# A change to a kernel

A Trainium2 kernel in raw Bass. Each change is traced through the code before it is run; then its result is given, and at the end why.

## The inputs

From the reference program:

~~~python
D_MODEL = 1024
BATCH = 1
SEQ = 128
DEPTH = 1
DEC_BATCH = 1
DEC_SEQ = 512
PAST_LEN = 256
GRID_W = 64
D_MIX = D_MODEL
N_MIXERS = 4
D_GROUP = D_MIX // N_MIXERS
MLSTM_HEADS = 4
MLSTM_DH = D_GROUP // MLSTM_HEADS
MLSTM_CHUNK = 64
GMLP_GROUPS = 4
GMLP_CHUNK = 128
GMLP_DG = D_GROUP // GMLP_GROUPS
POOL_WINDOWS = (2, 4, 8, 16)
POOL_DG = D_GROUP // len(POOL_WINDOWS)
CONV_W = 3
D_FF = 2816
FFN_CONV_W = 3
N_MOD = 6
N_GATE_COLS = 4 * MLSTM_HEADS
D_IN = 4 * D_GROUP + N_GATE_COLS + 2 * D_GROUP + D_GROUP + 3 * D_GROUP
EPS = 1e-6
POS_BASE = 10000.0
kernel_name = "hybrid_mlstm_gmlp_pool_conv_dit_step"
_drawn_inputs = setup_inputs
def setup_inputs(seed: int = 0) -> dict:
    key = jax.random.key(seed)
    ks = jax.random.split(key, 24)
    nrm = lambda k, s: jax.random.normal(k, s, jnp.float32)
    H = MLSTM_HEADS
    fg_base = jnp.linspace(3.0, 6.0, H, dtype=jnp.float32)
    zero_h = jnp.zeros((H,), jnp.float32)
    gate_base = jnp.stack([zero_h, fg_base, zero_h, fg_base], axis=0)
    return {
        "x_prompt": nrm(ks[0], (BATCH, SEQ, D_MODEL)),
        "x_sample": nrm(ks[1], (DEC_BATCH, DEC_SEQ, D_MODEL)),
        "state_C": 0.1 * nrm(ks[2], (DEC_BATCH, DEPTH, 2, H, MLSTM_DH, MLSTM_DH)),
        "state_n": 0.1 * nrm(ks[3], (DEC_BATCH, DEPTH, 2, H, MLSTM_DH)),
        "state_m": 0.5 * nrm(ks[4], (DEC_BATCH, DEPTH, 2, H)),
        "c": nrm(ks[5], (DEC_BATCH, D_MODEL)),
        "c_ctx": nrm(ks[6], (D_MODEL,)),
        "norm_g": 1.0 + 0.1 * nrm(ks[7], (DEPTH, 4, D_MODEL)),
        "ada_w": 0.5 * D_MODEL ** -0.5 * nrm(ks[8], (DEPTH, D_MODEL, N_MOD * D_MODEL)),
        "ada_b": 0.02 * nrm(ks[9], (DEPTH, N_MOD * D_MODEL)),
        "w_in": D_MODEL ** -0.5 * nrm(ks[10], (DEPTH, D_MODEL, D_IN)),
        "gate_b": gate_base[None] + 0.1 * nrm(ks[11], (DEPTH, 4, H)),
        "gmlp_ws": GMLP_CHUNK ** -0.5 * nrm(ks[12], (DEPTH, GMLP_GROUPS, GMLP_CHUNK, GMLP_CHUNK)),
        "gmlp_b": 1.0 + 0.1 * nrm(ks[13], (DEPTH, GMLP_GROUPS, GMLP_CHUNK)),
        "pool_w": POOL_DG ** -0.5 * nrm(ks[14], (DEPTH, len(POOL_WINDOWS), POOL_DG, POOL_DG)),
        "pool_scale": 1.0 + 0.1 * nrm(ks[15], (DEPTH, D_GROUP)),
        "conv_w": CONV_W ** -0.5 * nrm(ks[16], (DEPTH, CONV_W, D_GROUP)),
        "w_out": D_MIX ** -0.5 * nrm(ks[17], (DEPTH, D_MIX, D_MODEL)),
        "ffn_up": D_MODEL ** -0.5 * nrm(ks[18], (DEPTH, D_MODEL, 2 * D_FF)),
        "ffn_conv": FFN_CONV_W ** -0.5 * nrm(ks[19], (DEPTH, FFN_CONV_W, 2 * D_FF)),
        "ffn_down": D_FF ** -0.5 * nrm(ks[20], (DEPTH, D_FF, D_MODEL)),
    }
def setup_inputs(seed=0):
    import zlib
    import numpy as np
    out = dict(_drawn_inputs(seed))
    spreads = {}
    factors = {'state_C': 8.0, 'state_n': 5.874, 'state_m': 8.0, 'gmlp_b': 5.192, 'pool_scale': 6.499}
    for name, (base, spread) in spreads.items():
        noise = np.random.default_rng([zlib.crc32(name.encode()), seed]).standard_normal(out[name].shape)
        drawn = base * np.exp(spread * noise) if base else spread * noise
        out[name] = __import__('jax').numpy.asarray(drawn.astype(out[name].dtype))
    for name, factor in factors.items():
        out[name] = (out[name] * factor).astype(out[name].dtype)
    return out
~~~

## The kernel

This version passes the check below. Parts that the changes do not touch are left out, as marked.

~~~python
from contextlib import ExitStack
import concourse.bass as bass
from concourse import mybir
F32 = mybir.dt.float32
F32R = mybir.dt.float32r
BF16 = mybir.dt.bfloat16
ALU = mybir.AluOpType
ACT = mybir.ActivationFunctionType
P = 128
D = 1024
KC = D // P
TILES = 5
TOK = TILES * P
CTX = P
HALF = TOK // 2
HEADS, DH = 4, 64
DG = 256
D_FF = 2816
FT = D_FF // P
EPS = 1e-6
NEG = -1e30
SLOT = 4 * (DG + 16)
RING = 4
AHEAD = 3
Q0, K0, V0, O0, G0, GU0, GV0, PZ0, CB0, CC0, CX0 = 0, 256, 512, 768, 1024, 1040, 1296, 1552, 1808, 2064, 2320
# ... lines 26 to 42 stand in the diff
MUNITS = [(0, 0), (0, 1), (1, 0), (2, 0), (3, 0), (4, 0), (4, 1), (3, 1), (2, 1), (1, 1)]
OUT_ORDER = [6, 2, 7, 3, 4, 5, 0, 1]
PASS_TILES = [(0, 1, 2), (3, 4)]
# ... lines 46 to 53 left out
PLAN_DOWN = ([("ada", 11), ("k", 0, 0), ("k", 0, 1), ("p2", 11)] + [("k", 0, n) for n in range(2, FT)]
             + [("k", 1, 0), ("epi", 0), ("k", 1, 1), ("epi", 1), ("k", 1, 2), ("epi", 2)]
             + [("k", 1, n) for n in range(3, FT)] + [("epi", 3), ("epi", 4)])
def plan_units():
    units, upto = [], {}
    done_v = done_gv = False
    for s in PLAN:
# ... lines 61 to 67 stand in the diff
            units += [("vg", 0), ("vg", 1)]
            done_v = True
        elif s[0] == "gv" and not done_gv:
            units += [("gv", 0), ("gv", 1)]
            done_gv = True
        upto[s] = len(units)
# ... lines 74 to 88 left out
def plan_pairs(loops):
    readers = {"v": 2, "gf": 2, "ct": 2, "tr": 2}
    nfilled, ndrained, out = [0] * 4, [0] * 4, {}
    def use(key, pair, n):
        out[key] = (pair, nfilled[pair] + 1, ndrained[pair], ndrained[pair] + n)
        nfilled[pair] += 1
# ... lines 95 to 101 stand in the diff
            continue
        use(s, turn % 2, readers.get(s[0], 1))
        turn += 1
# ... lines 105 to 117 left out
def hybrid_trunk_layer(nc, x_prompt, x_sample, state_C, state_n, state_m, c, c_ctx, norm_g, ada_w, ada_b, w_in,
                       gate_b, gmlp_ws, gmlp_b, pool_w, pool_scale, conv_w, w_out, ffn_up, ffn_conv, ffn_down,
                       pos_row, pos_col, pool_edge, y_prompt, y_sample, new_C, new_n, new_m):
    LOOPS = 2 * FT // RING
    assert LOOPS * RING == 2 * FT
    UNITS, UPTO, UP0 = plan_units()
    assert UP0 % RING == 0
    USE = plan_pairs(LOOPS)
# ... lines 126 to 132 stand in the diff
    up_v = ffn_up[0].rearrange("(c p) n -> p c n", p=P)
    down_v = ffn_down[0].rearrange("(c p) n -> p c n", p=P)
    x_tile = [x_prompt[0]] + [x_sample[0, P * i:P * i + P, :] for i in range(TILES - 1)]
    y_tile = [y_prompt[0]] + [y_sample[0, P * i:P * i + P, :] for i in range(TILES - 1)]
    with ExitStack() as ctx:
# ... lines 138 to 146 left out
        def sb(name, shape, dt=F32):
            t, end = at(name, shape, dt, place["at"])
            place["at"] = (end + 31) // 32 * 32
            return t
        def sem(name):
            return ctx.enter_context(nc.semaphore(name))
        Hhi = sb("Hhi", [P, KC, TOK], F32R)
        Hlo = sb("Hlo", [P, KC, TOK], F32R)
        GATE = sb("GATE", [P, 2, D])
        RAW = sb("RAW", [P, RING, SLOT])
# ... lines 157 to 164 stand in the diff
        BCOL = sb("BCOL", [P, 6 * KC])
        SCOL = sb("SCOL", [P, 44])
        FW = sb("FW", [P, 3, 2 * FT])
        AMOD = sb("AMOD", [P, 2, 2, KC])
# ... lines 169 to 174 stand in the diff
        Y = sb("Y", [P, KC, TOK])
        QK = sb("QK", [P, 4, TOK])
        KT = sb("KT", [P, TILES, DG])
        V = sb("V", [P, TILES, DG])
        GV = sb("GV", [P, TILES, DG])
        WST = sb("WST", [P, 4, P])
        HA = sb("HA", [P, 2, TOK])
# ... lines 182 to 189 left out
        CST = sb("CST", [P, 2, 2, 2, P])
# ... lines 191 to 204 left out
        CND = sb("CND", [P, 2, KC])
        base = {}
# ... lines 207 to 212 left out
        POSC, _ = at("POSC", [P, 512], F32, base["QK"])
        POSR, _ = at("POSR", [P, 4, 512], F32, base["QK"] + 2048)
        XN, _ = at("XN", [P, 2, D], F32, base["KT"])
        SMALL, _ = at("SMALL", [44, P], F32, base["GV"])
        BROWS, _ = at("BROWS", [48, P], F32, base["GV"] + 512)
        FROWS, _ = at("FROWS", [44, 3, P], F32, base["GV"] + 1024)
        BSB, _ = at("BSB", [P, 2, P], F32, bg_at)
        CSO, _ = at("CSO", [P, 2, 2, DH], F32, base["Y"])
        BIG1, _ = at("BIG1", [36, TOK - CTX], F32, base["SA"] + 3072)
        WS, _ = at("WS", [P, 4, P], F32, base["GV"] + 2560)
        XS, _ = at("XS", [P, 2, D], F32, base["HA"])
        G2, _ = at("G2", [P, TILES, 2, 64], F32, base["SBb"])
        TMP, _ = at("TMP", [P, TOK], F32, base["SCb"])
# ... lines 226 to 230 left out
        ASLO, _ = at("ASLO", [P, 3, 392], F32R, r3)
# ... lines 232 to 240 left out
        raw_in = [sem(f"raw_in{i}") for i in range(RING)]
        hi_split, lo_split = sem("hi_split"), sem("lo_split")
        ada_used, chunk_used = sem("ada_used"), sem("chunk_used")
        filled = [sem(f"filled{i}") for i in range(4)]
        drained = [sem(f"drained{i}") for i in range(4)]
        consts_in, pool_in = sem("consts_in"), sem("pool_in")
        pos_in, pos_again = sem("pos_in"), sem("pos_again")
# ... lines 248 to 254 stand in the diff
        softplus, rows_ready = sem("softplus"), sem("rows_ready")
        psQ_even, psQ_full = sem("psQ_even"), sem("psQ_full")
        psM_full, psW_full = sem("psM_full"), sem("psW_full")
        psN_full, psC_full = sem("psN_full"), sem("psC_full")
        xe_ready, e_ready, we_ready = sem("xe_ready"), sem("e_ready"), sem("we_ready")
        s_ready, qw_ready, kw_ready = sem("s_ready"), sem("qw_ready"), sem("kw_ready")
        n_read, c_read, states_out = sem("n_read"), sem("c_read"), sem("states_out")
        pads_zero, conv_done, pooled = sem("pads_zero"), sem("conv_done"), sem("pooled")
        y_made, bg_in, bg_used = sem("y_made"), sem("bg_in"), sem("bg_used")
        x2_in, act_hi, act_lo = sem("x2_in"), sem("act_hi"), sem("act_lo")
        y_sq, y_root, x2_new = sem("y_sq"), sem("y_root"), sem("x2_new")
        n_sq, n_root, n_xn, n_lo = sem("n_sq"), sem("n_root"), sem("n_xn"), sem("n_lo")
        up_free, silu_out, ff_out, y_out = sem("up_free"), sem("silu_out"), sem("ff_out"), sem("y_out")
# ... lines 268 to 276 left out
        def cols(g):
            return slice(P * g, P * g + P)
        def wait_filled(eng, key):
            eng.wait_ge(filled[USE[key][0]], USE[key][1])
            return PAIR[USE[key][0]]
        def wait_free(eng, key):
            if USE[key][2]:
                eng.wait_ge(drained[USE[key][0]], USE[key][2])
            return PAIR[USE[key][0]]
        def wait_first_reader(eng, key):
            eng.wait_ge(drained[USE[key][0]], USE[key][2] + 1)
        def wait_copied(eng, key):
            eng.wait_ge(drained[USE[key][0]], USE[key][3])
        def raw_count(n):
            return 16 * sum(2 if UNITS[m][0] == "vg" else 1 for m in range(n % RING, n + 1, RING))
# ... lines 292 to 298 stand in the diff
        def slot_before(n):
            m = n - RING
            while m >= 0 and not is_split(m):
# ... lines 302 to 368 left out
        def _(sp):
            def source(u):
                if u[0] == "ada":
# ... lines 372 to 378 stand in the diff
                    q = u[1]
                    return [(0, 4, DG, win_v[:, 4 * q:4 * q + 4, V0:V0 + DG]),
# ... lines 381 to 383 left out
                return [(0, 1, D, (wout_v if u[0] == "out" else down_v)[:, u[1]:u[1] + 1, :])]
            def wait_raw(n):
                m = n - RING
# ... lines 387 to 393 stand in the diff
                slot = RAW[:, n % RING, :]
                for o, a, b, src in source(UNITS[n]):
                    if UNITS[n][0] == "vg":
# ... lines 397 to 399 left out
                    sp.dma_start(dst, src).then_inc(raw_in[n % RING], 16)
            consts = [(BROWS[:, :], ada_b[0].rearrange("(b n) -> b n", n=P)),
# ... lines 402 to 417 left out
            for s in range(RING):
                wait_raw(UP0 + s)
            with sp.Fori(0, LOOPS) as i:
                for s in range(RING):
                    sp.wait_ge(hi_split, i * RING + (splits_to[UP0] + s - RING + 1))
                    sp.wait_ge(lo_split, i * RING + (splits_to[UP0] + s - RING + 1))
                    col = i * (2 * P) + ((s // 2) * P + (s % 2) * D_FF)
                    sp.dma_start(RAW[:, s, 0:D].rearrange("p (a b) -> p a b", a=KC),
                                 up_v[:, :, bass.ds(col, P)]).then_inc(raw_in[s], 16)
# ... lines 427 to 432 left out
            sp.wait_ge(states_out, 16 * 8)
        @block.gpsimd
        def _(pool):
            made = [0]
            def make(ins):
                made[0] += 1
                ins.then_inc(pool_made, 1)
                pool.wait_ge(pool_made, made[0])
            make(pool.memset(IDENT[:, :], 0.0))
            make(pool.affine_select(out=IDENT[:, :], in_=IDENT[:, :], compare_op=ALU.not_equal, fill=1.0, base=0,
                                    pattern=[[-1, P]], channel_multiplier=1))
            make(pool.memset(ONES[:, :], 1.0))
            make(pool.memset(EPSC[:, :], EPS))
# ... lines 446 to 451 stand in the diff
            make(pool.affine_select(out=MASK[:, 1, :], in_=MASK[:, 1, :], compare_op=ALU.is_ge, fill=NEG, base=0,
                                    pattern=[[-1, P]], channel_multiplier=1))
            for d in range(2):
                for h in range(HEADS):
                    o = DH * (h % 2)
# ... lines 457 to 466 left out
            for d in range(2):
                pool.dma_start(M0[32 * d:32 * d + 4, :], state_m[0, 0, d].unsqueeze(1)).then_inc(pool_in, 16)
                for h in range(HEADS):
                    o = DH * (h % 2)
                    pool.dma_start(CST[o:o + DH, d, h // 2, 0, o:o + DH], state_C[0, 0, d, h]).then_inc(pool_in, 16)
            for w in range(4):
                o = DH * (w % 2)
                pool.dma_start(PWB[o:o + DH, w // 2, o:o + DH], pool_w[0, w]).then_inc(pool_in, 16)
# ... lines 475 to 484 left out
            wait_copied(pool, ("kt", 0))
            wait_copied(pool, ("kt", 1))
# ... lines 487 to 494 left out
            pool.wait_ge(y_made, 2)
            for g in range(TILES):
                pool.dma_start(X2[:, g, :], x_tile[g]).then_inc(x2_in, 16)
            for n in range(2):
                pool.dma_start(POSC[64 * n:64 * n + 64, :], pos_col).then_inc(pos_again, 16)
                pool.dma_start(POSR[64 * n:64 * n + 64, :, :], pos_row[n].partition_broadcast(64)).then_inc(pos_again, 16)
# ... lines 501 to 503 left out
        def _(act):
            n_link = [0]
            def link(ins):
                n_link[0] += 1
                ins.then_inc(alink, 1)
                act.wait_ge(alink, n_link[0])
            def load_x(g):
                act.dma_start(XS[:, g % 2, :], x_tile[g]).then_inc(x_in[g % 2], 16)
            act.dma_start(CND[:, 0, :], c_ctx.rearrange("(p c) -> p c", c=KC)).then_inc(cond_in, 16)
# ... lines 513 to 523 stand in the diff
                    u = split[0]
                    split[0] += 1
                    if not is_split(u):
                        continue
                    act.wait_ge(raw_in[u % RING], raw_count(u))
# ... lines 529 to 548 stand in the diff
            def modulate(k):
                scaled_copy(Y[:, k, 0:CTX], Y[:, k, 0:CTX], 0, 0, k)
# ... lines 551 to 557 stand in the diff
                        act.wait_ge(x_normed, TILES)
                    act.activation(QK[:, i, :].rearrange("p (h n) -> p h n", h=2), halves(t), ACT.Copy,
                                   scale=DH ** -0.5 if kind == "k" else 1.0).then_inc(drained[USE[s][0]], 1)
                elif kind == "v":
                    t = wait_filled(act, s)
                    g0, g1 = 2 * n, min(2 * n + 2, TILES)
                    act.activation(V[:, g0:g1, :], t[:, :].rearrange("p (g n) -> p g n", g=2)[:, 0:g1 - g0, 0:DG],
                                   ACT.Copy).then_inc(drained[USE[s][0]], 1)
                elif kind == "gi":
                    t = wait_filled(act, s)
                    act.activation(AR[:, :], t[0:64, 0:TOK], ACT.Copy).then_inc(drained[USE[s][0]], 1)
                elif kind == "gf":
                    t = wait_filled(act, s)
                    act.activation(LF[:, :], t[0:64, 0:TOK], ACT.Abs).then_inc(drained[USE[s][0]], 1)
                    wait_first_reader(act, s)
                    link(act.activation(LF[:, :], LF[:, :], ACT.Exp, scale=-1.0))
                    act.activation(LF[:, :], LF[:, :], ACT.Ln, bias=ONES[0:64, 0:1]).then_inc(softplus, 1)
                elif kind in ("kt", "gv"):
                    t = wait_filled(act, s)
                    g0, g1 = (0, 4) if n == 0 else (4, 5)
                    act.activation((KT if kind == "kt" else GV)[:, g0:g1, :],
                                   t[:, 0:DG * (g1 - g0)].rearrange("p (g n) -> p g n", n=DG),
                                   ACT.Copy).then_inc(drained[USE[s][0]], 1)
                elif kind == "ct":
                    t = wait_filled(act, s)
                    act.activation(COLS[:, :, 1, :], t[:, 0:TOK].rearrange("p (g k n) -> p g k n", g=TILES, k=2)[:, :, 1, :],
                                   ACT.Exp).then_inc(drained[USE[s][0]], 1)
# ... lines 585 to 614 left out
                elif kind == "pl":
                    t = wait_filled(act, s)
                    for a, b, o in ((0, CTX, 0), (512, 1024, CTX)):
                        last = act.activation(Y[:, 4 + n, o:o + b - a], t[:, a:b], ACT.Copy,
                                              scale=SCOL[:, 38 + n:39 + n])
# ... lines 620 to 655 left out
            def epilogue(stage, g):
# ... lines 657 to 661 left out
                act.activation(STAT[:, i, 1, g:g + 1], STAT[:, i, 0, g:g + 1], ACT.Sqrt, bias=EPSC[:, :],
                               scale=1.0 / D).then_inc(y_root, 1)
            for at_, s in enumerate(PLAN_OUT, len(PLAN)):
# ... lines 665 to 669 left out
                elif s[0] == "nrm":
# ... lines 671 to 675 left out
                    act.activation(STAT[:, 2, 1, g:g + 1], STAT[:, 2, 0, g:g + 1], ACT.Sqrt, bias=EPSC[:, :],
                                   scale=1.0 / D).then_inc(n_root, 1)
# ... lines 678 to 685 left out
            with act.Fori(0, LOOPS) as i:
                for s in range(RING):
# ... lines 688 to 691 left out
                    act.activation(WHI[:, u % RING, 0:D], RAW[:, u % RING, 0:D], ACT.Copy).then_inc(hi_split, 1)
                    pair, f, _, _ = USE[("up", s)]
                    q, r = s // 2, s % 2
                    act.wait_ge(filled[pair], i + f)
# ... lines 696 to 698 left out
                    last.then_inc(drained[pair], 1)
                    if r == 1:
                        act.wait_ge(up_free, i * RING + (RING + s + 1))
                        act.activation(CV[:, q, 1, :], CV[:, q, 1, :], ACT.Silu).then_inc(silu_out, 1)
            split[0] += 2 * FT
            act.wait_ge(ff_out, FT + 1)
# ... lines 705 to 713 left out
        def _(dve):
            n_link = [0]
            def link(ins):
                n_link[0] += 1
                ins.then_inc(vlink, 1)
                dve.wait_ge(vlink, n_link[0])
            split = [0]
            def split_to(n):
                while split[0] < n:
# ... lines 723 to 725 left out
                        continue
                    dve.wait_ge(hi_split, splits_to[u + 1])
                    wait_slot(dve, u)
# ... lines 729 to 745 stand in the diff
                                                    in0=MODC[:, 24 * sub + KC:24 * sub + 2 * KC, group], scalar=1.0,
                                                    in1=SCOL[:, 16 * sub:16 * sub + KC], op0=ALU.add, op1=ALU.mult)
                last.then_inc(mod2 if sub else mod1, 1)
            def shift_scale(s):
                t = wait_filled(dve, s)
                b, n = AD_BLOCKS[s[1]][0], len(AD_BLOCKS[s[1]])
                dve.tensor_tensor(MODC[:, b:b + n, :], t[:, 0:2 * n].rearrange("p (m g) -> p m g", g=2),
                                  BCOL[:, b:b + n].unsqueeze(2).to_broadcast([P, n, 2]), ALU.add)\
                    .then_inc(drained[USE[s][0]], 1)
# ... lines 755 to 800 stand in the diff
                dve.wait_ge(bg_in, 32 * (n + 1))
                c0 = 512 * (p % 2)
                for group in range(2):
                    last = dve.tensor_tensor(GATE[:, group, c0:c0 + 512], t[:, 512 * group:512 * group + 512],
                                             BG[:, 1, :], ALU.add)
                last.then_inc(drained[USE[key][0]], 1)
# ... lines 807 to 812 left out
            def gate_rows():
                dve.wait_ge(softplus, 1)
                link(dve.tensor_tensor(LF[:, :], NM[:, :], LF[:, :], ALU.subtract))
                dve.wait_ge(pool_made, made_all)
# ... lines 817 to 838 left out
                for d, r in ((0, slice(0, 4)), (1, slice(32, 36))):
                    for g in range(TILES):
                        if g:
# ... lines 842 to 844 left out
                            dve.tensor_scalar(WR[r, g, 0, :], NM[r, cols(g)], s1, None, op)
                        t = P * g if d else P * g + P - 1
                        last = dve.tensor_scalar(LF[r, cols(g)], AR[r, cols(g)], NM[r, t:t + 1], None, ALU.add)
                last.then_inc(rows_ready, 1)
            def mix(s):
                kind, n = s
# ... lines 851 to 860 stand in the diff
                    gb = GB[:, :].rearrange("p (d k h) -> p d k h", d=2, k=2)
                    for b, g in enumerate(range(2 * n, min(2 * n + 2, TILES))):
                        last = dve.tensor_tensor(
                            G2[:, g, :, :].rearrange("p k (d x) -> p d k x", d=2)[:, :, :, 0:HEADS],
                            t[:, 512 * b + DG:512 * b + DG + 16].rearrange("p (d k h) -> p d k h", d=2, k=2),
                            gb, ALU.add)
                    last.then_inc(drained[USE[s][0]], 1)
                elif kind == "gf":
                    t = wait_filled(dve, s)
                    wait_first_reader(dve, s)
                    dve.tensor_scalar(NM[:, :], t[0:64, 0:TOK], 0.0, None, ALU.min).then_inc(drained[USE[s][0]], 1)
                    wait_copied(dve, s)
                    gate_rows()
                elif kind == "mx":
                    t = wait_filled(dve, s)
                    dve.tensor_tensor(SA[:, n, 0:TOK].rearrange("p (g n) -> p g n", g=TILES),
                                      t[:, 0:TOK].rearrange("p (g n) -> p g n", g=TILES),
                                      BSB[:, n:n + 1, :].to_broadcast([P, TILES, P]), ALU.add)\
                        .then_inc(drained[USE[s][0]], 1)
                elif kind == "gu":
                    t = wait_filled(dve, s)
                    wait_copied(dve, ("mx", n))
                    dve.tensor_tensor(Y[:, 2 + n, :].rearrange("p (h n) -> p h n", h=2), halves(t),
                                      SA[:, n, 0:TOK].rearrange("p (h n) -> p h n", h=2), ALU.mult)\
                        .then_inc(drained[USE[s][0]], 1)
                    if n == 1:
                        wait_copied(dve, ("gu", 0))
                        wait_copied(dve, s)
                        dve.memset(SA[:, :, :], 0.0).then_inc(pads_zero, 1)
                elif kind == "ct":
                    t = wait_filled(dve, s)
                    wait_first_reader(dve, s)
                    dve.tensor_copy(COLS[:, :, 0, :],
                                    t[:, 0:TOK].rearrange("p (g k n) -> p g k n", g=TILES, k=2)[:, :, 0, :])\
                        .then_inc(drained[USE[s][0]], 1)
# ... lines 896 to 916 left out
                elif kind == "C":
# ... lines 918 to 925 left out
                    dve.tensor_tensor(h_out, num[:, :, 0, :], WE[:, :, 1, :], ALU.mult).then_inc(n_read, 1)
# ... lines 927 to 929 left out
                    if (g, d) in UPD:
# ... lines 931 to 933 left out
                        for h in range(HEADS):
                            o, j = DH * (h % 2), h // 2
                            r = slice(o, o + DH)
                            if g == 0:
                                dve.tensor_copy(CSO[r, d, j, :], upd[r, j, 0, o:o + DH])
                                last = dve.tensor_copy(NS[r, d, j:j + 1], upd[r, j, 1, 0:1])
                            else:
                                last = dve.scalar_tensor_tensor(out=CST[r, d, j, :, o:o + DH],
                                                                in0=CST[r, d, j, :, o:o + DH],
                                                                scalar=WE[r, j, 0, t:t + 1],
# ... lines 944 to 949 stand in the diff
                    for a, b, o in pieces(PC_, PS_):
                        last = dve.tensor_tensor(SA[:, 0, o:o + b - a], t[:, a:b], SA[:, 0, o:o + b - a], ALU.mult)
                    last.then_inc(drained[USE[s][0]], 1)
                    wait_copied(dve, s)
                    w = PADW - 2 * PC_
                    if n:
                        wait_copied(dve, ("cb", 0))
# ... lines 957 to 961 left out
                    dve.scalar_tensor_tensor(out=SBb[:, 0:w], in0=SA[:, 0, PC_ + 1:PC_ + 1 + w],
                                             scalar=SCOL[:, 36 + n:37 + n], in1=SBb[:, 0:w],
                                             op0=ALU.mult, op1=ALU.add).then_inc(conv_done, 1)
                elif kind == "cb":
# ... lines 966 to 968 left out
                    for a, b, o in pieces(0, PS_ - PC_):
                        last = dve.tensor_tensor(Y[:, 6 + n, y0:y0 + b - a], t[:, a:b], SBb[:, o:o + b - a], ALU.mult)
                        y0 += b - a
# ... lines 972 to 982 stand in the diff
                if j:
                    dve.wait_ge(pooled, 1)
                else:
                    wait_copied(dve, ("cb", 1))
                link(dve.tensor_tensor(SBb[:, 1:PADW], z[:, 0:PADW - 1], z[:, 1:PADW], ALU.add))
# ... lines 988 to 1091 left out
            base, per = n_link[0], 2 * RING
            split_base = splits_to[UP0 + AHEAD]
            with dve.Fori(0, LOOPS) as i:
                for s in range(RING):
# ... lines 1096 to 1107 left out
                    for k in (1, 2):
                        dve.wait_ge(vlink, i * per + (base + 2 * s + k))
                        dve.scalar_tensor_tensor(out=CV[:, q, r, :], in0=UP[:, q, r, k:k + AW],
                                                 scalar=FW[:, k, bass.ds(f, 1)], in1=CV[:, q, r, :],
                                                 op0=ALU.mult, op1=ALU.add).then_inc(vlink if k == 1 else up_free, 1)
                    if r == 1:
                        dve.wait_ge(silu_out, i * 2 + (q + 1))
                        dve.tensor_tensor(ACTF[:, bass.ds(i * 2 + q, 1), :], CV[:, q:q + 1, 0, :], CV[:, q:q + 1, 1, :],
                                          ALU.mult).then_inc(ff_out, 1)
# ... lines 1117 to 1131 left out
        def _(pe):
            def ada(key, first):
                t = wait_free(pe, key)
                for q in range(4):
                    u = first + q
                    pe.wait_ge(raw_in[u % RING], raw_count(u))
                    for k in range(2):
                        last = pe.matmul(t[0:2, 0:512], COND[:, 2 * q + k, :], RAW[:, u % RING, 512 * k:512 * k + 512],
                                         start=(q == 0 and k == 0), stop=(q == 3 and k == 1))
                    last.then_inc(ada_used if q < 3 else filled[USE[key][0]], 1)
# ... lines 1142 to 1159 stand in the diff
                for k in range(KC):
                    if wait_h:
                        pe.wait_ge(h_lo, k + 1)
                    for n, (w, h) in enumerate(((WHI, Hhi), (WHI, Hlo), (WLO, Hhi))):
# ... lines 1164 to 1175 left out
            def mix(s):
                kind, n = s
                if kind == "ada":
                    ada(s, UPTO[s] - 4)
                elif kind == "p2":
# ... lines 1181 to 1188 stand in the diff
                    pe.transpose(t[:, 44:92], BROWS[:, :], IDENT[0:48, 0:48])
                    for k in range(3):
# ... lines 1191 to 1193 left out
                    last.then_inc(filled[3], 1)
                elif kind == "xt":
                    pe.wait_ge(x_normed, n + 1)
# ... lines 1197 to 1199 left out
                    last.then_inc(filled[USE[s][0]], 1)
                elif kind in FEATURE:
# ... lines 1202 to 1204 left out
                    channel_tile(t, u % RING, s == ("q", 0)).then_inc(filled[USE[s][0]], 1)
                elif kind == "v":
# ... lines 1207 to 1211 left out
                    last.then_inc(filled[USE[s][0]], 1)
                elif kind == "gv":
# ... lines 1214 to 1218 left out
                    last.then_inc(filled[USE[s][0]], 1)
# ... lines 1220 to 1285 left out
                elif kind == "C":
# ... lines 1287 to 1289 left out
                    if carry:
                        pe.wait_ge(qw_ready, CARRY.index((g, d)) + 1)
                        pe.wait_ge(n0_set, 1)
# ... lines 1293 to 1315 left out
                elif kind == "pl":
                    pe.wait_ge(pooled, n + 1)
                    t = wait_free(pe, s)
# ... lines 1319 to 1325 stand in the diff
                _, half, k = s
                m = chunk_at[(stage,) + s]
                u = chunk_unit[m]
                last_k = (KC if stage == "out" else FT) - 1
                wait_split(pe, u)
                pe.wait_ge(act_lo, m + 1)
                for b, g in enumerate(PASS_TILES[half]):
# ... lines 1333 to 1341 left out
                    if k == last_k:
                        last.then_inc(filled[USE[key][0]], 1)
                if k < last_k:
                    last.then_inc(chunk_used, 1)
            pe.wait_ge(n_read, len(MUNITS))
            for s in PLAN_OUT:
                if s[0] == "k":
                    chunk("out", s)
                elif s[0] == "tr":
# ... lines 1351 to 1356 left out
                    last.then_inc(filled[USE[key][0]], 1)
# ... lines 1358 to 1378 left out
def _shape_tables():
# ... lines 1380 to 1386 left out
    rows = emb((TOK - CTX) // grid_w)
# ... lines 1388 to 1399 left out
def kernel(**inputs):
# ... lines 1401 to 1407 left out
    for name in _INS + list(tables):
        a = _np.ascontiguousarray(inputs[name] if name in inputs else tables[name])
        arrays[f"in_{name}_dram"] = a
        args.append(nc.dram_tensor(f"in_{name}_dram", a.shape, _mybir.dt.from_np(a.dtype), kind="ExternalInput").ap())
    for i, shape in enumerate(_OUTS):
        args.append(nc.dram_tensor(f"out_{i}_dram", shape, _mybir.dt.float32, kind="ExternalOutput").ap())
# ... lines 1414 to 1416 left out
~~~

## The check

Each version is built for the chip and then run in the instruction-level simulator with its race detector on. The run must end, and the outputs must be finite and agree with the reference within bounds. A version can fail by a data race, a semaphore race, a deadlock, NaN or inf, wrong values, a read of memory that it has not written, or a refusal by the build. The simulator fills memory that was never written with NaN and refuses most reads of bytes that still belong to an earlier tile. The race detector takes semaphore waits and drains, with what follows from them, as order. Queue order serves between TensorE's matmuls and transposes, except in the row-tile case below; on another engine it does not order a compute instruction's write after an earlier compute instruction's read, whatever the distance. It also counts as data races, when nothing orders them, two engines on one PSUM bank and 32-partition quadrant, reads included; two matmuls from different row tiles of one tiling mode into one bank and quadrant; and two Pool instructions in which different Q7 cores both read or both write the same 16 partitions, the cores being counted from each operand's start partition. A wait on an engine's compute instruction covers its earlier compute instructions. Most reads of SBUF or PSUM bytes last written under another tensor's name are refused, padding included.

## Change 1, to the kernel above

~~~diff
--- before.py
+++ after.py
@@ -26,17 +26,18 @@
 PADW, PC_, PS_ = 672, 8, 152
 UPW = TOK + 4
 AW = TOK + 2
-HEAD_STEPS = [("ad", 0), ("consts", 0), ("xt", 0), ("xt", 1), ("ad", 1), ("xt", 2), ("ad", 2), ("xt", 3), ("xt", 4),
-              ("ad", 3)]
+HEAD_STEPS = [("ad", 0), ("xs", 0), ("consts", 0), ("rows", 0), ("xs", 1), ("xt", 0), ("ad", 1), ("xs", 2), ("xt", 1),
+              ("rows", 1), ("ad", 2), ("xs", 3), ("xt", 2), ("rows", 2), ("xs", 4), ("xt", 3), ("ad", 3), ("xt", 4),
+              ("rows", 3)]
 MIX_STEPS = [
     ("q", 0), ("q", 1), ("k", 0), ("k", 1), ("v", 0), ("v", 1), ("v", 2), ("kt", 0), ("kt", 1), ("gi", 0), ("gf", 0),
     ("gv", 0), ("gv", 1), ("mx", 0), ("mx", 1), ("gu", 0), ("ct", 0),
-    ("B", 0), ("ad", 4), ("C", 0), ("gu", 1), ("B", 1), ("ad", 5), ("C", 1), ("cc", 0),
-    ("B", 2), ("ad", 6), ("C", 2), ("cx", 0), ("B", 3), ("ad", 7), ("C", 3), ("cb", 0),
-    ("B", 4), ("ad", 8), ("C", 4), ("cc", 1), ("B", 5), ("ad", 9), ("C", 5), ("cx", 1),
-    ("B", 6), ("ad", 10), ("C", 6), ("cb", 1), ("B", 7), ("ad", 11), ("C", 7), ("pz", 0), ("ada", 4),
-    ("B", 8), ("p2", 4), ("C", 8), ("pz", 1), ("pl", 0), ("B", 9), ("o", 0), ("C", 9), ("ada", 5), ("pl", 1),
-    ("o", 1), ("p2", 5)]
+    ("B", 0), ("ad", 4), ("C", 0), ("rows", 4), ("gu", 1), ("B", 1), ("ad", 5), ("C", 1), ("rows", 5), ("cc", 0),
+    ("B", 2), ("ad", 6), ("C", 2), ("rows", 6), ("cx", 0), ("B", 3), ("ad", 7), ("C", 3), ("rows", 7), ("cb", 0),
+    ("B", 4), ("ad", 8), ("C", 4), ("rows", 8), ("cc", 1), ("B", 5), ("ad", 9), ("C", 5), ("rows", 9), ("cx", 1),
+    ("B", 6), ("ad", 10), ("C", 6), ("rows", 10), ("cb", 1), ("B", 7), ("ad", 11), ("C", 7), ("rows", 11), ("pz", 0),
+    ("ada", 4), ("B", 8), ("p2", 4), ("C", 8), ("pz", 1), ("pl", 0), ("B", 9), ("o", 0), ("C", 9), ("ada", 5),
+    ("pl", 1), ("o", 1), ("p2", 5)]
 AD_BLOCKS = [range(4 * i, 4 * i + 4) for i in range(4)] + [range(24 + 2 * i, 26 + 2 * i) for i in range(8)]
 PLAN = HEAD_STEPS + MIX_STEPS
 FEATURE = {"q": Q0, "k": K0, "o": O0, "gu": GU0, "pz": PZ0, "cb": CB0, "cc": CC0, "cx": CX0}
@@ -61,7 +62,7 @@
         if s[0] == "ada":
             units += [("ada", s[1], q) for q in range(4)]
         elif s[0] == "ad":
-            units += [("ad", b) for b in AD_BLOCKS[s[1]]]
+            units += [("ad", s[1], q) for q in range(len(AD_BLOCKS[s[1]]))]
         elif s[0] in FEATURE:
             units.append(("ft", FEATURE[s[0]] + P * s[1]))
         elif s[0] == "v" and not done_v:
@@ -95,7 +96,7 @@
         ndrained[pair] += n
     turn = 0
     for s in PLAN:
-        if s[0] in "BC":
+        if s[0] in ("B", "C", "xs"):
             continue
         if s[0] in ("consts", "xt"):
             use(s, 3 if s[0] == "consts" else 2 + s[1] % 2, 1)
@@ -126,7 +127,7 @@
     NU = len(UNITS)
     NCONST = 16 * 13
     POOL_IN = 16 * 14
-    made_all = 24
+    made_all = 27
     ada_v = ada_w[0].rearrange("(p c) n -> p c n", c=KC)
     win_v = w_in[0].rearrange("(c p) n -> p c n", p=P)
     wout_v = w_out[0].rearrange("(c p) n -> p c n", p=P)
@@ -157,8 +158,9 @@
         WHI = sb("WHI", [P, RING, SLOT], F32R)
         WLO = sb("WLO", [P, RING, SLOT], F32R)
         JUNK = sb("JUNK", [P, D], BF16)
-        MODROW = sb("MODROW", [2, 512])
+        MODROW = sb("MODROW", [4, 512])
         SELG = sb("SELG", [2, 2, P])
+        SELHL = sb("SELHL", [4, 2])
         IDENT = sb("IDENT", [P, P])
         ONES = sb("ONES", [P, P])
         MODC = sb("MODC", [P, 6 * KC, 2])
@@ -169,6 +171,7 @@
         STAT = sb("STAT", [P, 4, 3, TILES])
         EPSC = sb("EPSC", [P, 1])
         COND = sb("COND", [P, KC, 2])
+        CONDHL = sb("CONDHL", [P, 4 * KC + P - 4], F32R)
         bg_at = place["at"]
         BG = sb("BG", [P, 2, 512])
         region = place["at"]
@@ -248,7 +251,8 @@
         x_in = [sem(f"x_in{i}") for i in range(2)]
         pool_made = sem("pool_made")
         vlink, alink = sem("vlink"), sem("alink")
-        cond_in, cond_silu, n0_set = sem("cond_in"), sem("cond_silu"), sem("n0_set")
+        cond_in, cond_silu, cond_split = sem("cond_in"), sem("cond_silu"), sem("cond_split")
+        n0_set = sem("n0_set")
         x_pos, x_sq, x_root, x_normed = sem("x_pos"), sem("x_sq"), sem("x_root"), sem("x_normed")
         h_act, h_dve = sem("h_act"), sem("h_dve")
         mod1, mod2, h_hi, h_lo = sem("mod1"), sem("mod2"), sem("h_hi"), sem("h_lo")
@@ -292,7 +296,7 @@
         def width(n):
             return SLOT if UNITS[n][0] == "vg" else D
         def is_split(n):
-            return UNITS[n][0] not in ("ad", "ada") or 0 <= n - UP0 - 2 * FT < AHEAD
+            return UNITS[n][0] != "ada" or 0 <= n - UP0 - 2 * FT < AHEAD
         splits_to = [sum(is_split(m) for m in range(n)) for n in range(NU + 1)]
         def wait_split(eng, n):
             eng.wait_ge(lo_split, splits_to[n + 1])
@@ -372,7 +376,8 @@
                     _, p, q = u
                     return [(0, 2, 512, ada_v[:, 2 * q:2 * q + 2, 512 * p:512 * p + 512])]
                 if u[0] == "ad":
-                    return [(0, KC, P, ada_v[:, :, P * u[1]:P * u[1] + P])]
+                    b, n = AD_BLOCKS[u[1]][0], len(AD_BLOCKS[u[1]])
+                    return [(0, KC // n, P * n, ada_v[:, KC // n * u[2]:KC // n * (u[2] + 1), P * b:P * (b + n)])]
                 if u[0] == "ft":
                     return [(0, KC, P, win_v[:, :, u[1]:u[1] + P])]
                 if u[0] == "vg":
@@ -387,7 +392,7 @@
                 if m >= 0 and is_split(m):
                     sp.wait_ge(hi_split, splits_to[m + 1])
                     sp.wait_ge(lo_split, splits_to[m + 1])
-                if m >= 0 and UNITS[m][0] in ("ad", "ada"):
+                if m >= 0 and UNITS[m][0] == "ada":
                     sp.wait_ge(release[m][0], release[m][1])
             def load(n):
                 wait_raw(n)
@@ -446,6 +451,17 @@
             make(pool.memset(SELG[:, :, :], 0.0))
             make(pool.affine_select(out=SELG[:, :, :], in_=SELG[:, :, :], compare_op=ALU.not_equal, fill=1.0, base=0,
                                     pattern=[[-1, 2], [0, P]], channel_multiplier=1))
+            make(pool.memset(SELHL[:, :], 1.0))
+            make(pool.affine_select(out=SELHL[:, :], in_=SELHL[:, :], compare_op=ALU.is_ge, fill=0.0, base=0,
+                                    pattern=[[-2, 2]], channel_multiplier=1))
+            make(pool.affine_select(out=SELHL[:, :], in_=SELHL[:, :], compare_op=ALU.is_ge, fill=0.0, base=1,
+                                    pattern=[[2, 2]], channel_multiplier=-1))
+            for g in range(1, TILES):
+                pool.wait_ge(x_in[g % 2], 16 * (g // 2 + 1))
+                if g == 1:
+                    pool.wait_ge(pos_in, 16 * 4)
+                pool.tensor_tensor(XS[:, g % 2, 0:512], XS[:, g % 2, 0:512], POSR[:, g - 1, :], ALU.add)
+                pool.tensor_tensor(XS[:, g % 2, 512:D], XS[:, g % 2, 512:D], POSC[:, :], ALU.add).then_inc(x_pos, 1)
             make(pool.memset(MASK[:, :, :], 0.0))
             make(pool.affine_select(out=MASK[:, 0, :], in_=MASK[:, 0, :], compare_op=ALU.is_ge, fill=NEG, base=0,
                                     pattern=[[1, P]], channel_multiplier=-1))
@@ -513,11 +529,11 @@
             act.dma_start(CND[:, 1, :], c[0].rearrange("(p c) -> p c", c=KC)).then_inc(cond_in, 16)
             load_x(0)
             load_x(1)
+            act.wait_ge(cond_in, 32)
+            act.activation(COND[:, :, :], CND[:, :, :].rearrange("p g c -> p c g"), ACT.Silu).then_inc(cond_silu, 1)
             for n in range(2):
                 act.dma_start(POSC[64 * n:64 * n + 64, :], pos_col).then_inc(pos_in, 16)
                 act.dma_start(POSR[64 * n:64 * n + 64, :, :], pos_row[n].partition_broadcast(64)).then_inc(pos_in, 16)
-            act.wait_ge(cond_in, 32)
-            act.activation(COND[:, :, :], CND[:, :, :].rearrange("p g c -> p c g"), ACT.Silu).then_inc(cond_silu, 1)
             split = [0]
             def split_to(n):
                 while split[0] < n:
@@ -529,20 +545,6 @@
                     wait_slot(act, u)
                     act.activation(WHI[:, u % RING, 0:width(u)], RAW[:, u % RING, 0:width(u)], ACT.Copy)\
                         .then_inc(hi_split, 1)
-            for g in range(TILES):
-                if g == 0:
-                    act.wait_ge(x_in[0], 16)
-                    act.wait_ge(pool_made, 4)
-                else:
-                    act.wait_ge(x_pos, g)
-                act.activation(JUNK[:, :], XS[:, g % 2, :], ACT.Square, accum_out=STAT[:, 0, 0, g:g + 1])\
-                    .then_inc(x_sq, 1)
-                act.wait_ge(x_sq, g + 1)
-                act.activation(STAT[:, 0, 1, g:g + 1], STAT[:, 0, 0, g:g + 1], ACT.Sqrt, bias=EPSC[:, :],
-                               scale=1.0 / D).then_inc(x_root, 1)
-                if g + 2 < TILES:
-                    act.wait_ge(x_normed, g + 1)
-                    load_x(g + 2)
             def scaled_copy(dst, src, sub, group, k):
                 return act.activation(dst, src, ACT.Identity, scale=AMOD[:, sub, group, k:k + 1],
                                       bias=MODC[:, (24 * sub) + k, group:group + 1])
@@ -551,7 +553,21 @@
                 scaled_copy(Y[:, k, CTX:TOK], Y[:, k, CTX:TOK], 0, 1, k).then_inc(h_act, 1)
             def mix(s):
                 kind, n = s
-                if kind in ("q", "k"):
+                if kind == "xs":
+                    if n == 0:
+                        act.wait_ge(x_in[0], 16)
+                        act.wait_ge(pool_made, 4)
+                    else:
+                        act.wait_ge(x_pos, n)
+                    act.activation(JUNK[:, :], XS[:, n % 2, :], ACT.Square, accum_out=STAT[:, 0, 0, n:n + 1])\
+                        .then_inc(x_sq, 1)
+                    act.wait_ge(x_sq, n + 1)
+                    act.activation(STAT[:, 0, 1, n:n + 1], STAT[:, 0, 0, n:n + 1], ACT.Sqrt, bias=EPSC[:, :],
+                                   scale=1.0 / D).then_inc(x_root, 1)
+                    if n + 2 < TILES:
+                        act.wait_ge(x_normed, n + 1)
+                        load_x(n + 2)
+                elif kind in ("q", "k"):
                     t = wait_filled(act, s)
                     i = 2 * (kind == "k") + n
                     if i == 0:
@@ -729,17 +745,13 @@
                     w = width(u)
                     dve.tensor_tensor(WLO[:, u % RING, 0:w], RAW[:, u % RING, 0:w], WHI[:, u % RING, 0:w].bitcast(F32),
                                       ALU.subtract).then_inc(lo_split, 1)
+            link(dve.memset(CONDHL[:, :].bitcast(F32), 0.0))
+            dve.wait_ge(cond_silu, 1)
+            parts = CONDHL[:, 0:4 * KC].rearrange("p (c n) -> p c n", c=KC)
+            link(dve.tensor_copy(parts[:, :, 0:4:2], COND[:, :, :]))
+            dve.tensor_tensor(parts[:, :, 1:4:2], COND[:, :, :], parts[:, :, 0:4:2].bitcast(F32), ALU.subtract)\
+                .then_inc(cond_split, 1)
             dve.memset(G2[:, :, :, :], 0.0)
-            def from_x(g):
-                t = wait_filled(dve, ("xt", g))
-                dve.tensor_copy(Y[:, :, cols(g)], t[:, :].rearrange("p (c n) -> p c n", c=KC))\
-                    .then_inc(drained[USE[("xt", g)][0]], 1)
-            def add_position(g):
-                dve.wait_ge(x_in[g % 2], 16 * (g // 2 + 1))
-                if g == 1:
-                    dve.wait_ge(pos_in, 16 * 4)
-                dve.tensor_tensor(XS[:, g % 2, 0:512], XS[:, g % 2, 0:512], POSR[:, g - 1, :], ALU.add)
-                dve.tensor_tensor(XS[:, g % 2, 512:D], XS[:, g % 2, 512:D], POSC[:, :], ALU.add).then_inc(x_pos, 1)
             def modulation(sub):
                 for group in range(2):
                     last = dve.scalar_tensor_tensor(out=AMOD[:, sub, group, :],
@@ -755,46 +767,15 @@
                 if b + n in (2 * KC, 5 * KC):
                     wait_copied(dve, s)
                     modulation(int(b > 2 * KC))
-            for g in range(TILES):
-                if g == 0:
-                    dve.wait_ge(x_in[0], 16)
-                if g + 1 < TILES:
-                    add_position(g + 1)
-                dve.wait_ge(x_root, g + 1)
-                if g:
-                    dve.wait_ge(x_pos, g)
-                link(dve.reciprocal(STAT[:, 0, 2, g:g + 1], STAT[:, 0, 1, g:g + 1]))
-                if g >= 2:
-                    wait_filled(dve, ("xt", g - 2))
-                dve.tensor_scalar(XN[:, g % 2, :], XS[:, g % 2, :], STAT[:, 0, 2, g:g + 1], None, ALU.mult)\
-                    .then_inc(x_normed, 1)
-                if g == 0:
-                    t = wait_filled(dve, ("consts", 0))
-                    dve.tensor_copy(SCOL[:, :], t[:, 0:44])
-                    dve.tensor_copy(BCOL[:, :], t[:, 44:92])
-                    dve.tensor_copy(FW[:, :, :], t[:, 92:92 + 3 * 44].rearrange("p (k n) -> p k n", k=3))
-                    dve.tensor_copy(WST[:, :, :], t[:, 512:1024].rearrange("p (g n) -> p g n", g=4))\
-                        .then_inc(drained[3], 1)
-                    wait_copied(dve, ("consts", 0))
-                else:
-                    from_x(g - 1)
-                if g < 3:
-                    shift_scale(("ad", g))
-            from_x(TILES - 1)
-            dve.wait_ge(pool_in, POOL_IN)
-            for d in range(2):
-                for h in range(HEADS):
-                    o, j = DH * (h % 2), h // 2
-                    last = dve.tensor_scalar(CST[o:o + DH, d, j, 1, o:o + DH], ONES[o:o + DH, 0:DH],
-                                             SCOL[o:o + DH, 40 + 2 * d + j:41 + 2 * d + j], None, ALU.mult)
-            last.then_inc(n0_set, 1)
             order_p2 = []
-            def ada(key, p):
+            def take_rows(key, rows, width, reader):
                 t = wait_filled(dve, key)
                 if order_p2:
                     wait_filled(dve, order_p2[-1])
-                dve.tensor_copy(MODROW[:, :], t[0:2, 0:512]).then_inc(drained[USE[key][0]], 1)
-                order_p2.append((key[0], "p2", p) if len(key) == 3 else ("p2", p))
+                dve.tensor_copy(MODROW[0:rows, 0:width], t[0:rows, 0:width]).then_inc(drained[USE[key][0]], 1)
+                order_p2.append(reader)
+            def ada(key, p):
+                take_rows(key, 2, 512, key[:-2] + ("p2", p))
             def piece2(key, p):
                 t = wait_filled(dve, key)
                 n = (4, 5, 10, 11).index(p)
@@ -851,10 +832,42 @@
                 if kind == "ada":
                     ada(s, n)
                 elif kind == "ad":
-                    if n > 2:
-                        shift_scale(s)
+                    take_rows(s, 4, P * len(AD_BLOCKS[n]), ("rows", n))
+                elif kind == "rows":
+                    shift_scale(s)
                 elif kind == "p2":
                     piece2(s, n)
+                elif kind == "xs":
+                    if n == 0:
+                        dve.wait_ge(x_in[0], 16)
+                    else:
+                        dve.wait_ge(x_pos, n)
+                    dve.wait_ge(x_root, n + 1)
+                    link(dve.reciprocal(STAT[:, 0, 2, n:n + 1], STAT[:, 0, 1, n:n + 1]))
+                    if n >= 2:
+                        wait_filled(dve, ("xt", n - 2))
+                    dve.tensor_scalar(XN[:, n % 2, :], XS[:, n % 2, :], STAT[:, 0, 2, n:n + 1], None, ALU.mult)\
+                        .then_inc(x_normed, 1)
+                elif kind == "consts":
+                    t = wait_filled(dve, s)
+                    dve.tensor_copy(SCOL[:, :], t[:, 0:44])
+                    dve.tensor_copy(BCOL[:, :], t[:, 44:92])
+                    dve.tensor_copy(FW[:, :, :], t[:, 92:92 + 3 * 44].rearrange("p (k n) -> p k n", k=3))
+                    dve.tensor_copy(WST[:, :, :], t[:, 512:1024].rearrange("p (g n) -> p g n", g=4))\
+                        .then_inc(drained[3], 1)
+                    wait_copied(dve, s)
+                elif kind == "xt":
+                    t = wait_filled(dve, s)
+                    dve.tensor_copy(Y[:, :, cols(n)], t[:, :].rearrange("p (c n) -> p c n", c=KC))\
+                        .then_inc(drained[USE[s][0]], 1)
+                elif kind == "kt" and n == 0:
+                    dve.wait_ge(pool_in, POOL_IN)
+                    for d in range(2):
+                        for h in range(HEADS):
+                            o, j = DH * (h % 2), h // 2
+                            last = dve.tensor_scalar(CST[o:o + DH, d, j, 1, o:o + DH], ONES[o:o + DH, 0:DH],
+                                                     SCOL[o:o + DH, 40 + 2 * d + j:41 + 2 * d + j], None, ALU.mult)
+                    last.then_inc(n0_set, 1)
                 elif kind == "v":
                     t = wait_filled(dve, s)
                     wait_first_reader(dve, s)
@@ -944,6 +957,8 @@
                                                                 in1=upd[r, j, :, o:o + DH], op0=ALU.mult, op1=ALU.add)
                         last.then_inc(c_read, 1)
                         dve.wait_ge(c_read, UPD.index((g, d)) + 1)
+                    if n == len(MUNITS) - 1:
+                        output_gate(0)
                 elif kind == "cx":
                     t = wait_filled(dve, s)
                     wait_copied(dve, ("cc", n))
@@ -972,11 +987,13 @@
                     last.then_inc(drained[USE[s][0]], 1)
                 elif kind == "pz":
                     pool_tile(n)
-                elif kind == "o":
-                    wait_copied(dve, s)
-                    if n == 0:
-                        dve.wait_ge(states_out, 16 * 8)
-                    dve.tensor_tensor(Y[:, n, :], TMP[:, :], HA[:, n, :], ALU.mult).then_inc(y_made, 1)
+                elif kind == "o" and n:
+                    output_gate(n)
+            def output_gate(n):
+                wait_copied(dve, ("o", n))
+                if n == 0:
+                    dve.wait_ge(states_out, 16 * 8)
+                dve.tensor_tensor(Y[:, n, :], TMP[:, :], HA[:, n, :], ALU.mult).then_inc(y_made, 1)
             def pool_tile(j):
                 wait_copied(dve, ("pz", j))
                 z = SA[:, 1, :]
@@ -1142,18 +1159,28 @@
             def shift_scale(s):
                 t = wait_free(pe, s)
                 n = len(AD_BLOCKS[s[1]])
-                for b in range(n):
-                    u = UPTO[s] - n + b
-                    pe.wait_ge(raw_in[u % RING], raw_count(u))
-                    for k in range(KC):
-                        last = pe.matmul(t[:, 2 * b:2 * b + 2], RAW[:, u % RING, cols(k)], COND[:, k, :],
-                                         start=(k == 0), stop=(k == KC - 1))
-                    last.then_inc(ada_used if b < n - 1 else filled[USE[s][0]], 1)
+                w, per = P * n, KC // n
+                for q in range(n):
+                    u = UPTO[s] - n + q
+                    wait_split(pe, u)
+                    for k in range(per):
+                        c = 4 * (per * q + k)
+                        for part in (WHI, WLO):
+                            last = pe.matmul(t[:, 0:w], CONDHL[:, c:c + P], part[:, u % RING, w * k:w * k + w],
+                                             start=(q == 0 and k == 0 and part is WHI),
+                                             stop=(q == n - 1 and k == per - 1 and part is WLO))
+                    last.then_inc(ada_used if q < n - 1 else filled[USE[s][0]], 1)
+            def columns(s):
+                wait_copied(pe, ("ad", s[1]))
+                t = wait_free(pe, s)
+                for m in range(len(AD_BLOCKS[s[1]])):
+                    last = pe.matmul(t[:, 2 * m:2 * m + 2], MODROW[:, cols(m)], SELHL[:, :], start=True, stop=True)
+                last.then_inc(filled[USE[s][0]], 1)
             def piece2(key, row_key):
                 wait_copied(pe, row_key)
                 t = wait_free(pe, key)
                 for group in range(2):
-                    last = pe.matmul(t[:, 512 * group:512 * group + 512], SELG[:, group, :], MODROW[:, :],
+                    last = pe.matmul(t[:, 512 * group:512 * group + 512], SELG[:, group, :], MODROW[0:2, :],
                                      start=True, stop=True)
                 last.then_inc(filled[USE[key][0]], 1)
             def channel_tile(t, n_or_slot, wait_h=False):
@@ -1181,8 +1208,10 @@
                     piece2(s, ("ada", n))
                 elif kind == "ad":
                     shift_scale(s)
+                elif kind == "rows":
+                    columns(s)
                 elif kind == "consts":
-                    pe.wait_ge(pool_made, 3)
+                    pe.wait_ge(pool_made, 9)
                     pe.wait_ge(consts_in, NCONST)
                     t = PAIR[3]
                     pe.transpose(t[:, 0:44], SMALL[:, :], IDENT[0:44, 0:44])
@@ -1319,7 +1348,7 @@
                     for a, b, o in ((0, CTX, PC_), (512, 1024, PS_)):
                         last = pe.matmul(t[:, a:b], PWB[:, n, :], SA[:, 1, o:o + b - a], start=True, stop=True)
                     last.then_inc(filled[USE[s][0]], 1)
-            pe.wait_ge(cond_silu, 1)
+            pe.wait_ge(cond_split, 1)
             for s in PLAN:
                 mix(s)
             def chunk(stage, s):
~~~

### Trace

1. The diff, in order.
 - HEAD_STEPS and MIX_STEPS gain "xs" and "rows" steps.
 - "ad" units become row chunks of `ada_w`.
 - `plan_pairs` skips "xs".
 - `made_all` becomes 27.
 - MODROW has 4 rows; SELHL, CONDHL and `cond_split` are new.
 - `is_split` now includes "ad", and the SP source and `wait_raw` follow.
 - Pool builds SELHL and adds positions to XS.
 - ACT issues Silu before the position DMAs, and its norm loop moves into `mix`.
 - DVE builds CONDHL, uses `take_rows`, moves its head loop into `mix`, and calls `output_gate(0)` inside C.
 - PE gets the new `shift_scale` and `columns`, MODROW[0:2] in `piece2`, and waits on pool_made 9 and on cond_split.

2. Chunk layout. For n=4, per=2 and w=512: unit q holds chunks 2q and 2q+1, 2·512 = 1024 = D elements. For n=2, per=4 and w=256: 4·256 = 1024. PE reads `part[:, u % RING, w * k:w * k + w]` with `c = 4 * (per * q + k)`. For q=3, k=1, n=4, c=28 and c+P=156, which is CONDHL's width 4·8+124. For q=1, k=3, n=2, c is again 28. The slices fit, and the row index `(p c)` matches CND's `(p c)`.

3. Is the hi/lo arithmetic right? `parts[:, :, 0:4:2]` puts hi of groups 0 and 1 in columns 0 and 2; `1:4:2` puts lo in 1 and 3. Output rows are hi0, lo0, hi1, lo1. SELHL keeps p-2j >= 0, then 1-p+2j >= 0, so column j is one on rows 2j and 2j+1. `columns` therefore gives hi+lo per group in columns 2m, 2m+1, the layout `p (m g)` that DVE reads. Columns of CONDHL beyond the chunk's four only feed unread output rows; the linked memset and the two part writes define all 156. Both WHI and WLO are multiplied in, so no product is lost.

4. PSUM flags. One start, at q=0, k=0, WHI, covers t[:, 0:w] with w at most 512, one bank. Nothing else writes this pair between the units. In `columns` each matmul starts its own group on disjoint columns; the Trainium skill's PSUM page says the start clears bits over the bank, not data, so finished columns survive.

5. Pool counts. IDENT gives 1 and 2, ONES 3, EPSC 4, SELG 5 and 6, SELHL 7, 8 and 9. PE waits 9 at "consts", which precedes ("rows", 0), so SELHL and IDENT are both ready. The total is 24+3 = 27. ACT's wait for 4 still means EPSC.

6. Position adds. Pool for g=1 waits x_in[1] >= 16 and pos_in >= 64, four DMAs. For g=2 it waits x_in[0] >= 32, for g=3 x_in[1] >= 32, for g=4 x_in[0] >= 48. load_x(3) is issued after x_normed 2, and DVE's step for that reads XS after x_pos 1, so the slot is free. The two halves of an add touch different columns on the same cores; x_pos on the second covers both. QK overlays POSC and POSR: ACT waits x_normed 5, which follows x_pos 4 on DVE, so the adds have finished reading. XS needs nothing from PSUM, so the bar on Pool there does not apply.

7. MODROW reuse. `take_rows` waits for the previous reader's fill through `order_p2[-1]`: ad1 waits rows0, ad4 waits rows3, ada4 waits rows11. PE's `columns` waits the copy of ("ad", n). For ("ada", 4) the reader key is ()+("p2", 4); for a three-part key the prefix remains. The write-after-read is closed by `wait_filled(dve, order_p2[-1])`.

8. Does the head deadlock? The pairs for ad0, rows0, ad1, rows1 are 0, 1, 0, 1. PE order is ad0, consts, rows0, xt0, ad1, xt1, rows1. DVE order is ad0, xs0, consts, rows0, xs1, xt0, ad1, xs2, xt1, rows1. xs2 needs xt0 filled, xs3 needs xt1, and xs4 needs xt2; each comes earlier on PE. ACT at xs0 waits x_normed 1, which DVE reaches after ad0. Pool waits only on loads and positions. No cycle appears in these orders; the main DVE and ACT loops and their split lookahead are left out.

9. Slots. `wait_raw` now waits both splits for "ad". `wait_slot` uses `release`, which existed for "ad" because the old `wait_raw` used it; there are still n-1 increments of ada_used plus one fill per step. The unit count is unchanged, so UP0 and RING alignment stay. PE waits `lo_split`, which follows hi.

10. Conditioning and constants. PE's cond_split follows DVE's wait on cond_silu, so COND in `ada` is covered. BCOL and SCOL are written at "consts", closed by `wait_copied`, before rows0. n0 moves to ("kt", 0), after POOL_IN and SCOL, and PE's C waits n0_set.

11. The gate. `output_gate(0)` runs at C 9. It waits for ACT's drain of ("o", 0), which precedes C 9 on PE and ACT. Does it read HA right after C 9 wrote it? The printed write `dve.tensor_tensor(h_out, ...).then_inc(n_read, 1)` is followed by three lines left out, and c_read is waited only if the unit is in UPD. Whether a wait covers the last HA write before the gate stands in left-out lines. If none does, the gate's read of HA on DVE is unordered with it. Placement after C 9 is the arithmetically right one, since unit (1,1) contributes to HA. For half 1, ACT's o 1 lies between.

12. Space grows by about 624+32 bytes per partition; the total cannot be formed from the printed lines.

13. Weighing. Layout, counts, slot reuse and the XS hand-over all close. The riskiest new access on the printed lines is the MODROW overwrite, closed by `wait_filled(dve, order_p2[-1])`. The HA read in the moved gate is the residual doubt and would appear as a data race. The forecast is a pass, with moderate confidence.

Verdict before the run: it passes the check (chance of passing: 64 in 100).

### Result

The version passed the check.

## Why change 1 passed

A near version failed with a data race:

~~~text
RaceCondition: Single-core race (core 0)
READ(SELHL_58) without proper synchronization with prior op WRITE(SELHL_58) which is Pool instruction #14, but this READ is only synchronized with Pool instructions through #8.
Prior Instruction I-595 :  PL TensorScalarAffineSelect wait:S[pool_made]>=8 out=[dt.float32@SELHL_58_set:[[2, 4], [1, 2]]] in=[R[Pool_zero], dt.float32@SELHL_58_set:[[2, 4], [1, 2]]] base=1 pattern=[[2, 2]] channel_multiplier=-1 compare_op=AluOpType.is_ge fill_value=nan  update:S[pool_made]++1
[cut]
~~~

From that version to this one:

~~~diff
--- before.py
+++ after.py
@@ -1212,5 +1212,5 @@
                     columns(s)
                 elif kind == "consts":
-                    pe.wait_ge(pool_made, 3)
+                    pe.wait_ge(pool_made, 9)
                     pe.wait_ge(consts_in, NCONST)
                     t = PAIR[3]
~~~

The near version broke at the new table SELHL, written by Pool and first read by PE in `columns`.

Counted from the printed `make` calls, IDENT takes `pool_made` to 2, ONES to 3, EPSC to 4, SELG to 6 and SELHL to 9. The passing version has `pe.wait_ge(pool_made, 9)` at "consts". That step comes before ("rows", 0) on PE, so all three SELHL writes are complete before the first read.

The near version waited for 3, which covers IDENT and ONES only. Its message names the last SELHL write, I-595, which waits for `pool_made` 8 and itself raises the count to 9. The message does not name the reader; it is likely the `columns` matmul of ("rows", 0). That step's other waits are `wait_copied(pe, ("ad", s[1]))` and `wait_free`, and neither follows that Pool write. From ("rows", 1) on, the earlier `x_normed` wait of ("xt", 1) rests on `x_pos`, which Pool raises after SELHL.

The deciding rule comes from the check and the message: only semaphore waits and drains, and what follows from them, order two engines. The Trainium skill's architecture page agrees that engines synchronise only through semaphores. In the earlier kernel there was no SELHL and 3 was enough; the printed transposes of "consts" read only IDENT.

The trace in hindsight. The forecast was right. Step 5 decided it: its count of 1 to 9 and the order of "consts" before ("rows", 0) show that the wait for 9 covers SELHL. The near version had the same count and order and lacked only that threshold. Step 13 named the MODROW overwrite as riskiest, while the near run shows the SELHL read was the one that broke.



Three steps leaned on left-out lines. Step 9 said `wait_slot` uses `release`, but its body is not printed. Step 8 left the ACT and DVE lookahead open, and step 11 left open the wait between the last HA write and `output_gate(0)`. Step 12 formed no space total. The pass settles these for the build and the simulator; no chip run shows them.

To carry over. When a change adds writes to a setup sequence that counts one semaphore, recount the sequence and compare it with the threshold of the wait that precedes the first reader of the new tensor, here 9 against an older 3.
